# Two-layer hybrid transformer block with FFNs, attention, retention and gated-MLP branches

A Trainium2 kernel in Tile, and a series of changes to it. Each change is traced through the code, then its result is given.

The kernel streams weight pieces through `raw` and `hl` slots, splits each into a high and a low F32R part, and forms the weight products from F32R matmuls of these parts accumulated in PSUM. The PE runs in code order. The main generator emits projections, and `run_sides` inserts steps of norms, attention units, retention and other side generators when the matmul clock `clk` or an event in `ev` allows it. The Vector and Scalar engines evacuate PSUM, compute softmax and activations, and with the Pool engine prepare the next pieces; DMA queues load data, mirror halves of `KK` and fill halves of `QS` from `ql`. FFN evacuations that need the norm row `st["R"]` are held in `st["q"]` until it exists. Tracked dependencies and tagged slots order everything else.

## The inputs

The reference program's inputs, by name, type and shape:

~~~text
x: float32 [1, 256, 1024]
ffn1_norm: float32 [2, 1024]
ffn1_w1: float32 [2, 1024, 5632]
ffn1_w2: float32 [2, 2816, 1024]
mix_norm: float32 [2, 1024]
w_in: float32 [2, 1024, 3864]
gm_ln_g: float32 [2, 512]
gm_ln_b: float32 [2, 512]
gm_ws: float32 [2, 4, 128, 128]
gm_bs: float32 [2, 4, 128]
ret_gn_g: float32 [2, 512]
ret_gn_b: float32 [2, 512]
cmp_pos: float32 [2, 2, 32, 64]
cmp_w1: float32 [2, 2, 2048, 128]
cmp_w2: float32 [2, 2, 128, 64]
w_branch_out: float32 [2, 3, 512, 1024]
w_merge_gate: float32 [2, 1024, 3072]
b_merge_gate: float32 [2, 3072]
w_o: float32 [2, 1024, 1024]
ffn2_norm: float32 [2, 1024]
ffn2_w1: float32 [2, 1024, 5632]
ffn2_w2: float32 [2, 2816, 1024]
final_norm: float32 [1024]
~~~

## The kernel

This version passes the check below. Parts that the changes do not touch are left out, as marked.

~~~python
from contextlib import ExitStack
import concourse.bass as bass
import concourse.tile as tile
from concourse import mybir
from concourse._compat import with_exitstack
F32 = mybir.dt.float32
F32R = mybir.dt.float32r
AF = mybir.ActivationFunctionType
ALU = mybir.AluOpType
AX = mybir.AxisListType
L = 2
D = 1024
T = 256
FF = 2816
NJ = FF // 128
EPS = 1e-6
NEG = -1e30
GC = 0.7978845608028654
GS = 0.21145921592590802
W2_SPLIT = (8, 8, 6)
SLOT = 1024
AHEAD = 2
FFN_SPLIT = 7
MIX_SPLIT = 5
HID = (2, 4, 5, 7)
WIDE = 7
W1_WIDE = 1
W1_WIDE_END = 22
WARM = 12
WAIT_NORM = 3.0
WAIT_POW = 1.0
WAIT_FIRST = 16.0
WAIT_FOLD = 3.0
WAIT_CMP = 7.0
WAIT_COPY = 0.5
WAIT_SCORE = 4.5
WAIT_PT = 3.5
WAIT_CB = 8.0
WAIT_GN = 3.5
WAIT_LN = 6.0
WAIT_GMLP = 10.0
def _pieces():
    w1 = [(8, 128)] * (2 * NJ)
    w2 = [(k, 128) for k in W2_SPLIT] * 8
    win = [(8, 128)] * 4 + [(3, 280), (3, 280), (2, 280)] + [(8, 128)] * 12 + [(4, 256)] * 8 + [(8, 128)] * 8
    merge = [(8, 128)] * (24 + 8 + 4)
    return (w1 + w2 + win + merge + [(8, 128)] * 8 + w1 + w2) * L
# ... lines 48 to 66 left out
    out: bass.AP,
):
    nc = tc.nc
    PSUM = bass.MemoryType.PSUM
    const = ctx.enter_context(tc.tile_pool(name="const", bufs=1))
    ring = ctx.enter_context(tc.tile_pool(name="ring", bufs=1))
    act = ctx.enter_context(tc.tile_pool(name="act", bufs=1))
    ps = ctx.enter_context(tc.tile_pool(name="ps", bufs=1, space=PSUM))
    ctx.enter_context(tc.manual_schedule(engines={mybir.EngineType.PE}))
    uid = [0]
    def nm(s):
        uid[0] += 1
        return f"{s}_{uid[0]}"
    def ctile(shape, src, eng, name, bufs=1):
        t = const.tile(shape, F32, tag=name, name=nm(name), bufs=bufs)
        eng.dma_start(t, src)
        return t
    def s8(dt=F32R):
        return act.tile([128, 2, 4, 256], dt, tag="s8", name=nm("s8"), bufs=6)
    def flat8(dt=F32):
        t = s8(dt)
        return [t[:, i].rearrange("p a b -> p (a b)") for i in range(2)]
    def x16():
        return act.tile([128, 2, 8, 256], F32R, tag="xhl", name=nm("xhl"), bufs=2)
    def t2(tag="t2", bufs=6):
        return act.tile([128, 512], F32, tag=tag, name=nm(tag), bufs=bufs)
    def small(n, tag="small", bufs=22):
        return act.tile([128, n], F32, tag=tag, name=nm(tag), bufs=bufs)
    def pmm():
        return ps.tile([128, 512], F32, tag="mm", name=nm("mm"), bufs=2)
    def psc():
        return ps.tile([128, 512], F32, tag="sc", name=nm("sc"), bufs=3)
    def pso():
        return ps.tile([128, 512], F32, tag="o", name=nm("o"), bufs=1)
    def pms():
        return ps.tile([128, 512], F32, tag="ms", name=nm("ms"), bufs=2)
    V = nc.vector
    S = nc.scalar
    G = nc.gpsimd
    clk = [0.0]
    sides = []
    def mm(o, lhsT, rhs, start, stop):
        nc.tensor.matmul(o, lhsT=lhsT, rhs=rhs, start=start, stop=stop)
        n = 1
        for d in rhs.shape[1:]:
            n *= d
        if lhsT.dtype == F32R:
            clk[0] += max(n / 2400.0, 0.107) + 0.0025
        else:
            clk[0] += max(4 * n / 2400.0, 0.214)
    def transpose(o, i):
        nc.tensor.transpose(o, i, ident)
        clk[0] += 0.109
    class Side:
        def __init__(self, gen):
            self.gen, self.wake, self.done = gen, clk[0], False
        def ready(self):
            w_ = self.wake
            return w_() if callable(w_) else clk[0] >= w_
        def step(self):
            try:
                d = next(self.gen)
                self.wake = d if callable(d) else clk[0] + d
            except StopIteration:
                self.done = True
                sides.remove(self)
    def side(gen):
        sd = Side(gen)
        sd.kind = gen.__name__
        sides.append(sd)
        return sd
    def run_sides():
        for sd in list(sides):
            if not sd.done and sd.ready():
                sd.step()
    def finish(cond, *kinds):
        while not cond():
            n = 0
            for sd in list(sides):
                if cond():
                    return
                if not sd.done and (not kinds or sd.kind in kinds) and (not callable(sd.wake) or sd.wake()):
                    sd.step()
                    n += 1
            assert n
# ... lines 152 to 155 left out
    def issue(cuts=1, between=None):
        kn, n = specs[len(queue)]
        raw = ring.tile([128, SLOT], F32, tag="raw", name=nm("raw"), bufs=3)
        hl = ring.tile([128, 2, SLOT], F32R, tag="hl", name=nm("hl"), bufs=4)
# ... lines 160 to 163 left out
        for c in range(cuts):
            if between:
                between(c)
            s_ = slice(c * m // cuts, (c + 1) * m // cuts)
            nc.sync.dma_start(raw[:, s_], src[:, s_])
            S.copy(hi[:, s_], raw[:, s_])
            cut = m if cuts > 1 else (kn * pool_lo[0] // 8) * n
            for e, a, b in ((V, s_.start, min(cut, s_.stop)), (G, max(cut, s_.start), s_.stop)):
                if a < b:
                    e.tensor_tensor(out=lo[:, a:b], in0=raw[:, a:b], in1=hi[:, a:b].bitcast(F32), op=ALU.subtract)
        w3 = hl[:, :, :m].rearrange("p c (k n) -> p c k n", n=n)
        queue.append([w3[:, :, k] for k in range(kn)])
    used = [0]
    def piece(kn, n, cuts=1, between=None, ahead=AHEAD):
        if between:
            issue(cuts, between)
        i = used[0]
        while len(queue) < len(specs) and len(queue) <= i + ahead:
            issue({1: 4, 2: 2}.get(len(queue), 1))
        used[0] += 1
        assert specs[i] == (kn, n)
        r, queue[i] = queue[i], None
        return r
    def mm_feat(o, wk, ak, first, last):
        n = len(wk)
        for i in range(n):
            wh, wl = wk[i][:, 0], wk[i][:, 1]
            ah, al = ak[i][:, 0], ak[i][:, 1]
            mm(o, lhsT=wh, rhs=ah, start=first and i == 0, stop=False)
            mm(o, lhsT=wh, rhs=al, start=False, stop=False)
            mm(o, lhsT=wl, rhs=ah, start=False, stop=last and i == n - 1)
            yield
    def mm_wide(o, wk, ak, first, last):
        n = len(wk)
        for i in range(n):
            mm(o.rearrange("p (a b) -> p a b", a=2), lhsT=wk[i][:, 0], rhs=ak[i], start=first and i == 0, stop=False)
            mm(o[:, 0:256], lhsT=wk[i][:, 1], rhs=ak[i][:, 0], start=False, stop=last and i == n - 1)
            yield
    def mm_pair(os_, wks, ak):
        n = len(ak)
        for i0, i1 in ((0, n - 2), (n - 2, n)):
            for o, wk in zip(os_, wks):
                yield from mm_feat(o, wk[i0:i1], ak[i0:i1], i0 == 0, i1 == n)
    def mm_tok(o, wk, ak, half, first, last):
        n = len(wk)
        t = slice(half * 128, half * 128 + 128)
        for i in range(n):
            wh, wl = wk[i][:, 0], wk[i][:, 1]
            ah, al = ak[i][:, 0], ak[i][:, 1]
            mm(o, lhsT=ah[:, t], rhs=wh, start=first and i == 0, stop=False)
            mm(o, lhsT=ah[:, t], rhs=wl, start=False, stop=False)
            mm(o, lhsT=al[:, t], rhs=wh, start=False, stop=last and i == n - 1)
            yield
    C = {}
    BF = mybir.dt.bfloat16
    g_norm = const.tile([128, 7, 8], F32, tag="gnorm", name="gnorm")
    nc.scalar.dma_start(g_norm, norms)
    xall = const.tile([128, 8, 256], F32, tag="x", name="x")
    xs = [xall[:, k] for k in range(8)]
    ones = const.tile([128, 128], F32, tag="ones", name="ones")
    G.memset(ones, 1.0)
    mhalf = const.tile([128, 4], F32, tag="mhalf", name="mhalf")
    G.memset(mhalf, -0.5)
    S.activation(mhalf[:, 2:4], mhalf[:, 0:2], AF.Copy)
    def warm(n):
        wp = pso()
        for i in range(n):
            nc.tensor.matmul(wp[:, 0:128], lhsT=ones, rhs=ones, start=True, stop=True)
    warm(WARM)
    def norm_begin(i):
        st = {"i": i, "n": 0, "q": []}
        if i < 6:
            hl = x16()
            st["h"], st["l"] = hl[:, 0], hl[:, 1]
            st["a"] = [hl[:, :, k] for k in range(8)]
        st["acc"] = act.tile([128, 256], F32, tag="acc", name=nm("acc"), bufs=1)
        return st
    def norm_tile(st, k, late=False):
        if st["i"] < 6:
            g = g_norm[:, st["i"], k:k + 1]
            S.activation(st["h"][:, k], xs[k], AF.Copy, scale=g)
            V.scalar_tensor_tensor(st["l"][:, k], xs[k], g, st["h"][:, k].bitcast(F32), op0=ALU.mult, op1=ALU.subtract)
        if late:
            return
        square(st, k)
    def square(st, k):
        last = st["n"] == 7 and st["i"] > 0
        if st["n"] == 0:
            G.tensor_tensor(out=st["acc"], in0=xs[k], in1=xs[k], op=ALU.mult)
        else:
            q = act.tile([128, 256], F32, tag="sq", name=nm("sq"), bufs=2)
            if last and st["i"] < 6:
                S.activation(q, xs[k], AF.Square)
            else:
                (V if last else G).tensor_tensor(out=q, in0=xs[k], in1=xs[k], op=ALU.mult)
            if last and st["i"] == 6:
                st["sq"] = q
            else:
                (V if last else G).tensor_tensor(out=st["acc"], in0=st["acc"], in1=q, op=ALU.add)
        st["n"] += 1
    def norm_col(st):
        p = pms()
        parts = [st["acc"]] + ([st["sq"]] if "sq" in st else [])
        for h in range(2):
            for n, t in enumerate(parts):
                mm(p[:, h:h + 1], lhsT=t[:, h * 128:h * 128 + 128], rhs=ones[:, 0:1], start=n == 0, stop=n == len(parts) - 1)
        c = small(2, "col", 2)
        V.tensor_scalar(c, p[:, 0:2], 1.0 / D, EPS, op0=ALU.mult, op1=ALU.add)
        r = small(2, "rcol", 2)
        G.tensor_tensor(out=r, in0=c, in1=mhalf[:, 0:2], op=ALU.pow)
        return r
    def norm_end(st, d0=WAIT_NORM, d1=WAIT_POW):
# ... lines 276 to 282 left out
        if st["i"] < 6:
            st["R"] = act.tile([128, 256], F32, tag="R", name=nm("R"), bufs=2)
# ... lines 285 to 287 left out
    def when_scaled(st, f):
        if "R" in st:
            f()
        else:
            st["q"].append(f)
    def scaled(st):
        return lambda: "R" in st
    def x_update(d, p, nst):
        for i in range(0, p.shape[-1], 256):
            V.scalar_tensor_tensor(xs[d], p[:, i:i + 256], 0.5, xs[d], op0=ALU.mult, op1=ALU.add)
        norm_tile(nst, d)
    def ffn(st, nxt, first=False, load=None):
        hs = []
        t4 = []
        def evac(j, p):
            R2 = st["R"][:, None, :].to_broadcast([128, 2, 256])
            if j % 4 == 0:
                t4[:] = [s8()]
            h4, l4 = t4[0][:, 0], t4[0][:, 1]
            t, u = t2(), t2()
            t3 = t.rearrange("p (a b) -> p a b", a=2)
            if isinstance(p, list):
                for n in range(2):
                    S.copy(t3[:, n], p[n][:, 256:512])
                    V.tensor_tensor(out=t3[:, n], in0=p[n][:, 0:256], in1=t3[:, n], op=ALU.add)
                V.tensor_tensor(out=t3, in0=t3, in1=R2, op=ALU.mult)
            elif isinstance(p, tuple):
                for n in range(2):
                    V.tensor_tensor(out=t3[:, n], in0=p[n][:, 0:256], in1=st["R"], op=ALU.mult)
            else:
                V.tensor_tensor(out=t3, in0=p.rearrange("p (a b) -> p a b", a=2), in1=R2, op=ALU.mult)
            S.activation(u[:, 0:256], t[:, 0:256], AF.Silu)
            V.tensor_tensor(out=u[:, 256:512], in0=u[:, 0:256], in1=t[:, 256:512], op=ALU.mult)
            S.copy(h4[:, j % 4], u[:, 256:512])
            V.tensor_tensor(out=l4[:, j % 4], in0=u[:, 256:512], in1=h4[:, j % 4].bitcast(F32), op=ALU.subtract)
            hs.append(t4[0][:, :, j % 4])
        for j in range(NJ):
            if j == 4:
                pool_lo[0] = FFN_SPLIT
                if load is not None:
                    side(loads(load))
            wide = W1_WIDE <= j < W1_WIDE_END if not first else 4 <= j < W1_WIDE_END
            p = [pmm(), psc()] if wide else pmm() if j % 2 == 0 else psc()
            if wide:
                for half in range(2):
                    yield from mm_wide(p[half], piece(8, 128), st["a"], True, True)
                when_scaled(st, lambda j=j, p=p: evac(j, p))
                continue
            if j == 0 and not first:
                wks = [piece(8, 128), piece(8, 128)]
                p = (p, psc())
                yield from mm_pair([p[0][:, 0:256], p[1][:, 0:256]], wks, st["a"])
            for half in range(2):
                if j == 0 and not first:
                    break
                if first and j == 0 and half == 0:
                    def xload(c):
                        nc.sync.dma_start(xall[:, 2 * c:2 * c + 2], x[:, 2 * c:2 * c + 2])
                        for k in (2 * c, 2 * c + 1):
                            norm_tile(st, k, True)
                    wk = piece(8, 128, 4, xload)
                    for k in range(8):
                        square(st, k)
                else:
                    wk = piece(8, 128)
                yield from mm_feat(p[:, half * 256:half * 256 + 256], wk, st["a"], True, True)
            when_scaled(st, lambda j=j, p=p: evac(j, p))
        if len(hs) < NJ:
            finish(scaled(st))
        pool_lo[0] = 8
        nst = norm_begin(nxt)
        for d in range(8):
            p = pmm()
            f, o = (mm_wide, p) if d < WIDE else (mm_feat, p[:, 0:256])
            k = 0
            for n in W2_SPLIT:
                wk = piece(n, 128)
                yield from f(o, wk, hs[k:k + n], k == 0, k + n == NJ)
                k += n
# ... lines 367 to 369 left out
    def gelu2(z, o, n):
        q = t2()[:, :n]
        S.activation(q, z, AF.Square, scale=GS)
        V.scalar_tensor_tensor(q, q, 1.0, z, op0=ALU.add, op1=ALU.mult)
        S.activation(q, q, AF.Tanh, scale=GC)
        V.scalar_tensor_tensor(o, q, 1.0, z, op0=ALU.add, op1=ALU.mult)
    P = {}
    def loads(l):
        yield 0.0
        if l == 0:
            C["alibi"] = const.tile([128, 8, 256], BF, tag="alibi", name="alibi")
            tmp = s8(F32)
            for i in range(2):
                nc.sync.dma_start(tmp[:, i], c_alibi[:, 4 * i:4 * i + 4])
# ... lines 384 to 391 left out
        for g in range(4):
            G.tensor_tensor(out=P["wt"][:, g], in0=P["wt"][:, g], in1=tri, op=ALU.mult)
        P["w2c"] = ctile([128, 192], cw2[:, l], nc.sync, "w2c")
        P["pos"] = ctile([128, 2, 16], cpos[:, l], nc.sync, "pos")
        P["gnc"] = ctile([128, 2, 4], gn[:, l], nc.sync, "gnc")
        P["bm"] = ctile([128, 24], bmg[:, l], nc.sync, "bm")
        V.tensor_scalar(P["bm"], P["bm"], 0.5, None, op0=ALU.mult)
    def mixer(l, st, nxt):
# ... lines 400 to 403 left out
        QT = x16()
        QS = QT[:, 0].rearrange("p (g j) t -> p g j t", g=2)
        tb = s8(F32).rearrange("p i a b -> p (i a) b")
        QZa = tb[:, 0:4].rearrange("p (b v) t -> p b v t", b=2)
        QZ = [QZa[:, b] for b in range(2)]
        kTr = [tb[:, 4], tb[:, 5]]
        vr = [tb[:, 6:8].rearrange("p a b -> p (a b)"), t2("vr2", 1)]
        for z in QZ:
            G.memset(z[0:64, 1], 0.0)
            G.memset(z[64:128, 0], 0.0)
        dd, AT0 = flat8()
        AT1, sg = flat8()
        vls, gus = flat8()
        yns = dd.rearrange("p (i a) -> p i a", i=2)
        dd = dd.rearrange("p (i v t) -> p i v t", i=2, v=2)
        sg = sg.rearrange("p (h t) -> p h t", h=4)
        ATs = [AT0, AT1]
        VZ = [QT[:, 1, 4 * i:4 * i + 4].rearrange("p a b -> p (a b)").rearrange("p (k b c d) -> p k b c d", k=2, b=2, c=4) for i in range(2)]
        for z in VZ:
            G.memset(z.bitcast(F32)[:, :, :, 1:3], 0.0)
        KK = act.tile([128, 2, 2, 528], F32R, tag="ks", name=nm("ks"), bufs=1)
        G.memset(KK.bitcast(F32)[:, :, :, 0:16], 0.0)
        KS = [KK[:, 0], KK[:, 1]]
        HX = act.tile([128, 4, 2, 16], F32, tag="hx", name=nm("hx"), bufs=1)
        G.memset(HX, 0.0)
        VC = t2("vc", 1).rearrange("p (j c) -> p j c", j=4)
        yh, yl, yt, ms = {}, {}, {}, []
        ev = set()
        def new_y(b):
            yt[b] = s8()
            yh[b], yl[b] = yt[b][:, 0], yt[b][:, 1]
        new_y(1)
        def has(*names):
            return lambda: all(n in ev for n in names)
        def mirror(lo, hi):
            yield WAIT_COPY
            f = KK.bitcast(F32)
            nc.sync.dma_start(f[64:128, :, 0, lo:hi], f[0:64, :, 0, lo:hi])
            nc.sync.dma_start(f[0:64, :, 1, lo:hi], f[64:128, :, 1, lo:hi])
            ev.add(f"k{lo}")
        def split_k(src, lo, hi):
            for v in range(2):
                s_ = slice(v * 64, v * 64 + 64)
                S.copy(KS[0][s_, v, lo:hi], src(v)[s_])
                V.tensor_tensor(out=KS[1][s_, v, lo:hi], in0=src(v)[s_], in1=KS[0][s_, v, lo:hi].bitcast(F32), op=ALU.subtract)
            side(mirror(lo, hi))
        cT = t2()
        def compress():
            hid = []
            yield has("cT")
            c3 = cT.rearrange("p (i t) -> p i t", i=2)
            for v in range(2):
                nc.sync.dma_start(dd[0:64, :, v], c3[v * 64:v * 64 + 64])
                nc.sync.dma_start(dd[64:128, :, v, 0:255], c3[v * 64:v * 64 + 64, :, 1:256])
            for i in range(2):
                X = t2()[:, 0:480]
# ... lines 460 to 465 left out
                Xk = X.rearrange("p (k n) -> p k n", n=30)
                S.copy(Xs[i][:, :, 0], Xk)
                V.tensor_tensor(out=Xs[i][:, :, 1], in0=Xk, in1=Xs[i][:, :, 0].bitcast(F32), op=ALU.subtract)
            for i in range(2):
                yield has(f"c1{i}")
                pc = t2()[:, 0:256]
                S.copy(pc[0:60], pcs[i][0:60, 0:256])
                yield WAIT_FOLD
# ... lines 474 to 495 left out
        def hidden(n):
            i, hf = n // 2, n % 2
            if hf == 0:
                pcs.append(pms())
            wk = piece(8, 128)
            for k in range(8):
                mm(pcs[i][0:60, 0:256].rearrange("p (c n) -> p c n", c=2), lhsT=Xs[i][:, 8 * hf + k].rearrange("p c n -> p (c n)"), rhs=wk[k],
                   start=hf == 0 and k == 0, stop=hf == 1 and k == 7)
                yield
            if hf:
                ev.add(f"c1{i}")
        gate = []
        os, scs = {}, {}
        def unit(qt, g):
            qs = slice(qt * 128, qt * 128 + 128)
            nk = 128 * (qt + 1)
            if g == 0:
                scs[qt] = act.tile([128, 128], F32, tag="scc", name=nm("scc"), bufs=2)
# ... lines 514 to 516 left out
            for j in range(4):
# ... lines 518 to 520 left out
                if qt == 0:
                    p = psc()
                    for i in range(2):
                        mm(p[:, 0:288].rearrange("p (b n) -> p b n", b=2), lhsT=q_, rhs=KS[i][:, g, 0:512].rearrange("p (b n) -> p b n", b=2)[:, :, 0:144],
                           start=i == 0, stop=i == 1)
                    sv = [p[:, 16:144], p[:, 160:288]]
                else:
                    p, p2 = psc(), psc()
                    for i in range(2):
                        mm(p[:, 0:272], lhsT=q_, rhs=KS[i][:, g, 0:272], start=i == 0, stop=i == 1)
                    for i in range(2):
                        mm(p2[:, 0:256], lhsT=q_, rhs=KS[i][:, g, 272:528], start=i == 0, stop=i == 1)
                    sv = [p[:, 16:272], p2[:, 0:256]]
                Pt = act.tile([128, 2, 256], F32, tag="P", name=nm("P"), bufs=5)
                mx = small(2)
                sm = small(2)
                for b in range(2):
                    V.tensor_tensor_reduce(out=Pt[:, b, 0:nk], in0=sv[b], in1=alibi[:, g * 4 + j, 256 - nk:256], scale=1.0,
# ... lines 539 to 541 left out
                for b in range(2):
                    S.activation(Pt[:, b, 0:nk], Pt[:, b, 0:nk], AF.Exp, bias=mx[:, b:b + 1], accum_out=sm[:, b:b + 1])
                cf = small(2)
                V.reciprocal(cf, sm)
                V.tensor_tensor(out=cf, in0=cf, in1=gate[qt][:, g * 4 + j, 1:3], op=ALU.mult)
                V.tensor_scalar(Pt[:, 0, 0:nk], Pt[:, 0, 0:nk], cf[:, 0:1], None, op0=ALU.mult)
                S.activation(Pt[:, 1, 0:nk], Pt[:, 1, 0:nk], AF.Copy, scale=cf[:, 1:2])
                Ps.append(Pt)
                yield WAIT_SCORE
            ev.add(f"s{qt}{g}")
            yield 2.5
            if g == 0:
                if qt == 1:
                    yield has("yc0")
                os[qt] = pso()
            o = os[qt]
            banks = [(b, kb) for b in range(2) for kb in range(qt + 1)]
            PT = {}
            def pv(n):
                b, kb = banks[n]
                ph, pl = PT.pop(n)
                vh, vl_ = (VZ[i][:, kb, b, 2 * g:2 * g + 2].rearrange("p c d -> p (c d)") for i in range(2))
                mm(o, lhsT=vh, rhs=ph, start=g == 0 and n == 0, stop=False)
                mm(o, lhsT=vl_, rhs=ph, start=False, stop=False)
                mm(o, lhsT=vh, rhs=pl, start=False, stop=False)
            for n, (b, kb) in enumerate(banks):
                pt = psc()
                for j in range(4):
                    transpose(pt[:, j * 128:j * 128 + 128], Ps[j][:, b, kb * 128:kb * 128 + 128])
                ph = act.tile([128, 512], F32R, tag="ph", name=nm("ph"), bufs=2)
                pl = act.tile([128, 512], F32R, tag="pl", name=nm("pl"), bufs=1)
                S.copy(ph, pt)
                V.tensor_tensor(out=pl, in0=pt, in1=ph.bitcast(F32), op=ALU.subtract)
                PT[n] = (ph, pl)
                if n == len(banks) - 1:
                    ev.add(f"t{qt}{g}")
                yield WAIT_PT
                pv(n)
            ev.add(f"u{qt}{g}")
        def cmp_branch(qt):
            yield has(f"s{qt}0", f"s{qt}1")
            sc = scs[qt]
            s3 = sc.rearrange("p (h n) -> p h n", n=16)
            mx = small(8)
            V.tensor_reduce(out=mx, in_=s3, axis=AX.X, op=ALU.max)
            V.tensor_tensor(out=s3, in0=s3, in1=mx[:, :, None].to_broadcast([128, 8, 16]), op=ALU.subtract)
            S.activation(sc, sc, AF.Exp)
            yield 2.0
            V.tensor_tensor(out=sc, in0=sc, in1=ccmp[:, 1, qt].rearrange("p j g n -> p (j g n)"), op=ALU.mult)
            sm = small(8)
            V.tensor_reduce(out=sm, in_=s3, axis=AX.X, op=ALU.add)
            V.tensor_scalar(sm, sm, 1e-30, None, op0=ALU.max)
            V.reciprocal(sm, sm)
            V.tensor_tensor(out=sm.rearrange("p (j g) -> p g j", g=2), in0=sm.rearrange("p (j g) -> p g j", g=2),
                            in1=gate[qt][:, :, 0].rearrange("p (g j) -> p g j", g=2), op=ALU.mult)
            V.tensor_tensor(out=s3, in0=s3, in1=sm[:, :, None].to_broadcast([128, 8, 16]), op=ALU.mult)
            yield WAIT_CB
            p = pms()
            transpose(p[:, 0:128], sc)
            ct = act.tile([128, 128], F32, tag="sct", name=nm("sct"), bufs=1)
            S.copy(ct, p[:, 0:128])
            yield 3.0
            yield has(f"u{qt}0", f"u{qt}1", "yalloc")
            o = os[qt]
            for j in range(4):
                mm(o[:, j * 128:j * 128 + 128], lhsT=VC[:, j], rhs=ct, start=False, stop=j == 3)
            qs = slice(qt * 128, qt * 128 + 128)
            o3 = o.rearrange("p (j t) -> p j t", j=4)
            S.copy(yh[2][:, :, qs], o3)
            V.tensor_tensor(out=yl[2][:, :, qs], in0=o3, in1=yh[2][:, :, qs].bitcast(F32), op=ALU.subtract)
            ev.add(f"yc{qt}")
        def attention():
            yield has("cmp", "q", "k0", "k16", "v")
            yield 4.0
            for qt in range(2):
                for g in range(2):
                    side(unit(qt, g))
                    yield has(f"s{qt}{g}")
                side(cmp_branch(qt))
        def retention():
            yield has("qr", "kr")
            yield 2.0
            AT = []
            for b in range(2):
                for jb in range(2):
                    ni = 256 - 128 * jb
                    p = pms()
                    p3 = p[:, 0:2 * ni].rearrange("p (h i) -> p h i", h=2)
                    mm(p3, lhsT=kTr[b][:, jb * 128:jb * 128 + 128], rhs=QZ[b][:, :, jb * 128:256], start=True, stop=True)
                    A3 = ATs[b][:, 512 * jb:512 * jb + 2 * ni].rearrange("p (h i) -> p h i", h=2)
                    V.tensor_tensor(out=A3, in0=p3, in1=decay[:, 2 * b:2 * b + 2, 0:ni], op=ALU.mult)
                    AT.append(A3)
                    yield 2.5
            yield has("vr", "cmp")
            yield 1.5
            for it in range(2):
                o = pms()
                for h in range(4):
                    for jb in range(it + 1):
                        mm(o[:, h * 128:h * 128 + 128], lhsT=AT[2 * (h // 2) + jb][:, h % 2, (it - jb) * 128:(it - jb) * 128 + 128],
                           rhs=vr[jb][:, h * 128:h * 128 + 128], start=jb == 0, stop=jb == it)
                stt = small(24, "bn", 2)
                mv = small(8)
                mv3 = mv.rearrange("p (h c) -> p h c", c=2)
                for h in range(4):
                    V.bn_stats(stt[:, h * 6:h * 6 + 6], o[:, h * 128:h * 128 + 128])
                    V.bn_aggr(mv3[:, h], stt[:, h * 6:h * 6 + 6])
                rs = small(8)
                V.tensor_scalar(rs[:, 0:4], mv3[:, :, 1], EPS, None, op0=ALU.add)
                G.tensor_tensor(out=rs[:, 4:8], in0=rs[:, 0:4], in1=mhalf, op=ALU.pow)
                yn = yns[:, it]
                yield WAIT_GN
                for h in range(4):
                    V.tensor_scalar(yn[:, h * 128:h * 128 + 128], o[:, h * 128:h * 128 + 128], mv3[:, h, 0:1], rs[:, 4 + h:5 + h],
                                    op0=ALU.subtract, op1=ALU.mult)
            yield 7.0
            yield has("sg")
            yield 2.0
            for it in range(2):
                yn = yns[:, it]
                p = pms()
                y = t2()
                ts_ = slice(it * 128, it * 128 + 128)
                for h in range(4):
                    hs = slice(h * 128, h * 128 + 128)
# ... lines 667 to 680 left out
        def gv_evac(c):
            def f(p):
                for h in range(2):
                    S.activation(vls[:, 512 * h + c * 256:512 * h + c * 256 + 256], p[:, h * 256:h * 256 + 256], AF.Copy, scale=st["r"][:, h:h + 1])
                if c:
                    side(gv_norm())
            return f
# ... lines 688 to 726 left out
        side(retention())
        def feat(n, f, pair=False, after=None):
            for j in range(0, n, 2):
                p = pmm()
                if pair:
                    p = (p[:, 0:256], psc()[:, 0:256])
                    wks = [piece(8, 128), piece(8, 128)]
                    yield from mm_pair(p, wks, a)
                    when_scaled(st, lambda p=p: f(0, p))
                    return
                else:
                    for i in range(2):
                        wk = piece(8, 128)
                        yield from mm_feat(p[:, i * 256:i * 256 + 256], wk, a, True, True)
                        if after is not None and after + j + i in HID:
                            yield from hidden(HID.index(after + j + i))
                when_scaled(st, lambda j=j, p=p: f(j, p.rearrange("p (a b) -> p a b", a=2)))
        def R2():
            return st["R"][:, None, :].to_broadcast([128, 2, 256])
        def tok(cuts, n, f):
            if n > 256:
                ps_ = [psc(), pmm()]
                k = 0
                for m in cuts:
                    wk = piece(m, n)
                    for i in range(m):
                        for h in range(2):
                            yield from mm_tok(ps_[h][:, 0:n], wk[i:i + 1], a[k:k + 1], h, k == 0, k == 7)
                        k += 1
                for h in range(2):
                    when_scaled(st, lambda h=h: f(h, ps_[h]))
            else:
                wk = []
                for i, m in enumerate(cuts):
                    wk += piece(m, n, ahead=min(AHEAD, 3 - i))
                p = pmm()
                for h in range(2):
                    yield from mm_tok(p[:, h * n:h * n + n], wk, a, h, True, True)
                when_scaled(st, lambda: f(p))
        def f_c(i, o):
            for n in range(2):
                V.tensor_tensor(out=cT[:, n * 256:n * 256 + 256], in0=o[n], in1=st["R"], op=ALU.mult)
            ev.add("cT")
        def f_qr(j, o):
            for v in range(2):
                s_ = slice(v * 64, v * 64 + 64)
                V.tensor_tensor(out=QZa[s_, :, v], in0=o[s_], in1=R2()[s_], op=ALU.mult)
            ev.add("qr")
        def f_k(j, o):
            kf = t2()
            V.tensor_tensor(out=kf.rearrange("p (a b) -> p a b", a=2), in0=o, in1=R2(), op=ALU.mult)
            split_k(lambda v: kf, 16, 528)
        def f_v(h, p):
            t = t2()
            S.activation(t[:, 0:280], p[:, 0:280], AF.Copy, scale=st["r"][:, h:h + 1])
            t4 = t[:, 0:256].rearrange("p (b c d) -> p b c d", b=2, c=2)
            for b in range(2):
                S.copy(VZ[0][:, h, b, 0:4:3], t4[:, b])
                V.tensor_tensor(out=VZ[1][:, h, b, 0:4:3], in0=t4[:, b], in1=VZ[0][:, h, b, 0:4:3].bitcast(F32), op=ALU.subtract)
            gt = small(24, "gate", 2)
            S.activation(gt, t[:, 256:280], AF.Tanh, scale=0.5)
            V.tensor_scalar(gt, gt, 0.5, 0.5, op0=ALU.mult, op1=ALU.add)
            gate.append(gt.rearrange("p (h b) -> p h b", b=3))
            if h:
                ev.add("v")
        def f_q(j, o):
            qf = t2()
            q3 = qf.rearrange("p (a b) -> p a b", a=2)
            V.scalar_tensor_tensor(q3, o, 0.125, R2(), op0=ALU.mult, op1=ALU.mult)
            ql = act.tile([128, 2, 256], F32R, tag="ql", name=nm("ql"), bufs=1)
            for v in range(2):
                s_ = slice(v * 64, v * 64 + 64)
                S.copy(QS[s_, v, j:j + 2], q3[s_])
                V.tensor_tensor(out=ql[s_], in0=q3[s_], in1=QS[s_, v, j:j + 2].bitcast(F32), op=ALU.subtract)
            f = QS.bitcast(F32)
            nc.sync.dma_start(f[64:128, 0, j:j + 2], ql.bitcast(F32)[0:64])
            nc.sync.dma_start(f[0:64, 1, j:j + 2], ql.bitcast(F32)[64:128])
            if j == 2:
                ev.add("q")
        def f_kr(b, o):
            V.tensor_tensor(out=tb[:, 4:6], in0=o, in1=R2(), op=ALU.mult)
            ev.add("kr")
        def f_vr(c):
            def f(p):
                for h in range(2):
                    S.activation(vr[h][:, c * 256:c * 256 + 256], p[:, h * 256:h * 256 + 256], AF.Copy, scale=st["r"][:, h:h + 1])
                if c:
                    ev.add("vr")
            return f
        def f_g(j, o):
            z, t = t2(), t2()
            V.tensor_tensor(out=z.rearrange("p (a b) -> p a b", a=2), in0=o, in1=R2(), op=ALU.mult)
            S.activation(t, z, AF.Tanh, scale=0.5)
            V.scalar_tensor_tensor(sg[:, j:j + 2].rearrange("p a b -> p (a b)"), t, 1.0, z, op0=ALU.add, op1=ALU.mult)
            if j == 2:
                ev.add("sg")
        def f_u(g, o):
            z = t2()
            V.tensor_tensor(out=z.rearrange("p (a b) -> p a b", a=2), in0=o, in1=R2(), op=ALU.mult)
            gu = gus[:, 256 * g:256 * g + 512]
            gelu2(z, gu, 512)
            side(gmlp(g, gu[:, 0:256]))
            side(gmlp(g + 1, gu[:, 256:512]))
        yield from feat(2, f_c, True)
        yield from feat(2, f_k)
        yield from tok((3, 3, 2), 280, f_v)
        pool_lo[0] = MIX_SPLIT
        yield from feat(4, f_q, after=0)
        yield from feat(2, f_qr, after=4)
        yield from feat(2, f_kr, after=6)
        for c in range(2):
            yield from tok((4, 4), 256, gv_evac(c))
        for c in range(2):
            yield from tok((4, 4), 256, f_vr(c))
        yield from feat(4, f_u)
        yield from feat(4, f_g)
        def gates(idx):
            p = pmm()
            for n, i in enumerate(idx):
                wk = piece(8, 128)
                yield from mm_feat(p[:, n * 256:n * 256 + 256], wk, a, True, True)
            t = t2("tg", 2)
            V.tensor_tensor(out=t.rearrange("p (a b) -> p a b", a=2), in0=p.rearrange("p (a b) -> p a b", a=2), in1=R2(), op=ALU.mult)
            for n, i in enumerate(idx):
                h = t[:, n * 256:n * 256 + 256]
                S.activation(h, h, AF.Tanh, scale=0.5, bias=bm[:, i:i + 1])
            return t
        def outs(pairs, wks, alloc=pmm):
            p = alloc()
            for n, (b, d) in enumerate(pairs):
                yield from mm_feat(p[:, n * 256:n * 256 + 256], wks[n], [yt[b][:, :, k] for k in range(4)], True, True)
            return p
        mv_ = []
        t_prev = yield from gates((0, 8))
        for d in range(8):
            if d < 7:
                t_next = yield from gates((d + 1, d + 9))
            if d == 0:
                finish(has("ya0", "ya1", "ya2", "ya3", "yb"), "retention", "gmlp", "gv_norm")
                mv_.extend(m.rearrange("p a b -> p (a b)") for m in ms)
            wk = piece(8, 128)
# ... lines 868 to 874 left out
        def split_mix(d, n):
            src = mv_[d // 4][:, d % 4 * 256:(d % 4 + n) * 256]
            h = mx_["h"][:, d:d + n].rearrange("p a b -> p (a b)")
            S.copy(h, src)
            V.tensor_tensor(out=mx_["l"][:, d:d + n].rearrange("p a b -> p (a b)"), in0=src, in1=h.bitcast(F32), op=ALU.subtract)
# ... lines 880 to 921 left out
    def drive(gen):
        while True:
            try:
                next(gen)
            except StopIteration as e:
                return e.value
            run_sides()
    def first_norm(st):
        yield 0.0
        nc.sync.dma_start(sq3, c_sq)
        yield from norm_end(st, WAIT_FIRST, 2.5)
    st = norm_begin(0)
    sq3 = const.tile([128, 2, 128], F32, tag="sq3", name="sq3")
    ident, tri = sq3[:, 0, :], sq3[:, 1, :]
    fold = const.tile([128, 30], F32, tag="fold", name="fold")
# ... lines 937 to 954 left out
    def put(m, kn):
        n = m.shape[1]
        for k in range(0, m.shape[0], kn * 128):
            b = m[k:k + kn * 128].reshape(-1, 128, n)
            parts.append(b.transpose(1, 0, 2).reshape(-1))
    def put_w2(m):
        for d in range(8):
            k = 0
            for n in W2_SPLIT:
                put(m[k * 128:(k + n) * 128, d * 128:(d + 1) * 128], n)
                k += n
    def put_w1(m):
        for j in range(NJ):
            put(m[:, j * 128:(j + 1) * 128], 8)
            put(m[:, FF + j * 128:FF + (j + 1) * 128], 8)
# ... lines 970 to 994 left out
        def put_gate(c):
            put(a["w_merge_gate"][l][:, c * 128:c * 128 + 128], 8)
# ... lines 997 to 1054 left out
_ORDER = ["w", "x", "norms", "gn", "bmg", "lnp", "bs", "wst", "cw2", "cpos", "c_sq", "c_alibi", "c_decay", "c_cmp", "c_vm"]
def kernel(**inputs):
# ... lines 1057 to 1062 left out
    for name in _ORDER:
        v = laid[name]
        arrays[f"in_{name}_dram"] = v
        args.append(nc.dram_tensor(f"in_{name}_dram", v.shape, mybir.dt.from_np(v.dtype), kind="ExternalInput").ap())
    args.append(nc.dram_tensor("out_0_dram", (128, 8, T), F32, kind="ExternalOutput").ap())
# ... lines 1068 to 1073 left out
~~~

## The check

Each version is built for the chip and then run in the instruction-level simulator with its race detector on. The run must end, and the outputs must be finite and agree with the reference within bounds. A version can fail by a data race (a PSUM bank conflict among them), a semaphore race, a deadlock, NaN or inf, wrong values, a read of memory that it has not written, or a refusal by the build. The simulator fills memory that was never written with NaN and refuses most reads of bytes that still belong to an earlier tile. Tile gives a tile its slot at its first write; tiles of one tag take their slots in the order in which the code first writes them, while other ready work may be reordered; a deadlock over slots is found when the kernel is built.

## Change 1, to the kernel above

~~~diff
--- before.py
+++ after.py
@@ -26,10 +26,10 @@
 WIDE = 7
 W1_WIDE = 1
 W1_WIDE_END = 22
-WARM = 12
+WARM = 11
 WAIT_NORM = 3.0
 WAIT_POW = 1.0
-WAIT_FIRST = 16.0
+WAIT_FIRST = 16.5
 WAIT_FOLD = 3.0
 WAIT_CMP = 7.0
 WAIT_COPY = 0.5
@@ -73,6 +73,7 @@
     act = ctx.enter_context(tc.tile_pool(name="act", bufs=1))
     ps = ctx.enter_context(tc.tile_pool(name="ps", bufs=1, space=PSUM))
     ctx.enter_context(tc.manual_schedule(engines={mybir.EngineType.PE}))
+    const.tile([128, 24], F32, tag="align", name="align")
     uid = [0]
     def nm(s):
         uid[0] += 1
@@ -90,7 +91,7 @@
         return act.tile([128, 2, 8, 256], F32R, tag="xhl", name=nm("xhl"), bufs=2)
     def t2(tag="t2", bufs=6):
         return act.tile([128, 512], F32, tag=tag, name=nm(tag), bufs=bufs)
-    def small(n, tag="small", bufs=22):
+    def small(n, tag="small", bufs=19):
         return act.tile([128, n], F32, tag=tag, name=nm(tag), bufs=bufs)
     def pmm():
         return ps.tile([128, 512], F32, tag="mm", name=nm("mm"), bufs=2)
@@ -193,6 +194,14 @@
             mm(o, lhsT=wh, rhs=al, start=False, stop=False)
             mm(o, lhsT=wl, rhs=ah, start=False, stop=last and i == n - 1)
             yield
+    def mm_chunks(o, wk, ak):
+        for c in range(4):
+            for j, (cw, ca) in enumerate(((0, 0), (0, 1), (1, 0))):
+                for k in (2 * c, 2 * c + 1):
+                    mm(o, lhsT=wk[k][:, cw], rhs=ak[k][:, ca], start=k == 0 and j == 0, stop=k == 7 and j == 2)
+            yield
+    def gate_pool(t):
+        G.tensor_copy(small(1), t.bitcast(F32)[:, 0:1])
     def mm_wide(o, wk, ak, first, last):
         n = len(wk)
         for i in range(n):
@@ -346,10 +355,12 @@
                         for k in (2 * c, 2 * c + 1):
                             norm_tile(st, k, True)
                     wk = piece(8, 128, 4, xload)
+                    gate_pool(queue[2][7][:, 1])
                     for k in range(8):
                         square(st, k)
-                else:
-                    wk = piece(8, 128)
+                    yield from mm_chunks(p[:, 0:256], wk, st["a"])
+                    continue
+                wk = piece(8, 128)
                 yield from mm_feat(p[:, half * 256:half * 256 + 256], wk, st["a"], True, True)
             when_scaled(st, lambda j=j, p=p: evac(j, p))
         if len(hs) < NJ:
~~~

This change splits the first FFN piece's matmuls into chunks through `mm_chunks`, puts a Pool copy from `queue[2]` ahead of the squares through `gate_pool`, adds an `align` tile, cuts `small` to 19 slots and retunes `WARM` and `WAIT_FIRST`. Two things are to be checked: whether `queue[2]` is issued and its low half produced without waiting on `gate_pool`, and whether 19 `small` slots suffice in first-write order.

At `j == 0`, `piece(8, 128, 4, xload)` issues entry 0 and then continues while `len(queue) <= i + ahead`, which is 2. Entries 0, 1 and 2 exist when it returns, and only `queue[0]` becomes `None`. Entry 2 has two cuts, so `cut = m` and the Vector engine subtracts its whole low half. The three entries take three of three `raw` and three of four `hl` slots. None of this reads a Pool result of `gate_pool`, so the copy waits on it and never the reverse.

The tile of `gate_pool` has no reader. In the printed lines `mx`, `sm` and `cf` are last read before the next yield; only `mv` and `rs` of `retention` cross `yield WAIT_GN`. In code order these hold at most five at once, against 19 slots.

`mm_chunks` yields every six matmuls of 0.1095, so `first_norm` begins its 16.5 at `clk` 1.314. With `norm_col`'s 0.428 and the 2.5, its waits end at 20.9955. The yield at 21.12 still precedes the first matmul of `j == 4`.

Verdict: it passes the check.

Result: the version passed the check.

## Change 2, to the kernel above

This one passes the check and is taken as given; a later change starts from it.

~~~diff
--- before.py
+++ after.py
@@ -26,7 +26,6 @@
 WIDE = 7
 W1_WIDE = 1
 W1_WIDE_END = 22
-WARM = 12
 WAIT_NORM = 3.0
 WAIT_POW = 1.0
 WAIT_FIRST = 16.0
@@ -35,6 +34,8 @@
 WAIT_COPY = 0.5
 WAIT_SCORE = 4.5
 WAIT_PT = 3.5
+WAIT_VR = 3.5
+WAIT_P = (2.5, 4.5, 2.5, 2.5)
 WAIT_CB = 8.0
 WAIT_GN = 3.5
 WAIT_LN = 6.0
@@ -73,6 +74,7 @@
     act = ctx.enter_context(tc.tile_pool(name="act", bufs=1))
     ps = ctx.enter_context(tc.tile_pool(name="ps", bufs=1, space=PSUM))
     ctx.enter_context(tc.manual_schedule(engines={mybir.EngineType.PE}))
+    const.tile([128, 24], F32, tag="align", name="align")
     uid = [0]
     def nm(s):
         uid[0] += 1
@@ -90,7 +92,7 @@
         return act.tile([128, 2, 8, 256], F32R, tag="xhl", name=nm("xhl"), bufs=2)
     def t2(tag="t2", bufs=6):
         return act.tile([128, 512], F32, tag=tag, name=nm(tag), bufs=bufs)
-    def small(n, tag="small", bufs=22):
+    def small(n, tag="small", bufs=19):
         return act.tile([128, n], F32, tag=tag, name=nm(tag), bufs=bufs)
     def pmm():
         return ps.tile([128, 512], F32, tag="mm", name=nm("mm"), bufs=2)
@@ -225,11 +227,25 @@
     mhalf = const.tile([128, 4], F32, tag="mhalf", name="mhalf")
     G.memset(mhalf, -0.5)
     S.activation(mhalf[:, 2:4], mhalf[:, 0:2], AF.Copy)
-    def warm(n):
+    def warm():
         wp = pso()
-        for i in range(n):
+        z = s8()
+        zf = z.rearrange("p a b c -> p (a b c)")
+        V.memset(zf.bitcast(F32)[:, 0:1024], 0.5)
+        V.memset(zf.bitcast(F32)[:, 1024:2048], 0.5)
+        zb = act.tile([128, 1024], BF, tag="P", name=nm("zb"), bufs=5)
+        V.memset(zb, 0.5)
+        for i in range(6):
             nc.tensor.matmul(wp[:, 0:128], lhsT=ones, rhs=ones, start=True, stop=True)
-    warm(WARM)
+        for i in range(4):
+            nc.tensor.matmul(wp, lhsT=zf[:, 1024:1152], rhs=zf[:, 0:512], start=True, stop=True)
+        for i in range(4):
+            nc.tensor.matmul(wp, lhsT=zf[:, 1032:1160], rhs=zf[:, 8:520], start=True, stop=True)
+        for i in range(4):
+            nc.tensor.matmul(wp.rearrange("p (a b) -> p a b", a=2), lhsT=zf[:, 512:640], rhs=z[:, :, 0], start=True, stop=True)
+        for i in range(4):
+            nc.tensor.matmul(wp, lhsT=zb[:, 512:640], rhs=zb[:, 0:512], start=True, stop=True)
+    warm()
     def norm_begin(i):
         st = {"i": i, "n": 0, "q": []}
         if i < 6:
@@ -438,8 +454,8 @@
         def mirror(lo, hi):
             yield WAIT_COPY
             f = KK.bitcast(F32)
-            nc.sync.dma_start(f[64:128, :, 0, lo:hi], f[0:64, :, 0, lo:hi])
-            nc.sync.dma_start(f[0:64, :, 1, lo:hi], f[64:128, :, 1, lo:hi])
+            G.dma_start(f[64:128, :, 0, lo:hi], f[0:64, :, 0, lo:hi])
+            G.dma_start(f[0:64, :, 1, lo:hi], f[64:128, :, 1, lo:hi])
             ev.add(f"k{lo}")
         def split_k(src, lo, hi):
             for v in range(2):
@@ -549,7 +565,7 @@
                 Ps.append(Pt)
                 yield WAIT_SCORE
             ev.add(f"s{qt}{g}")
-            yield 2.5
+            yield WAIT_P[2 * qt + g]
             if g == 0:
                 if qt == 1:
                     yield has("yc0")
@@ -633,7 +649,7 @@
                     AT.append(A3)
                     yield 2.5
             yield has("vr", "cmp")
-            yield 1.5
+            yield WAIT_VR
             for it in range(2):
                 o = pms()
                 for h in range(4):
@@ -799,8 +815,8 @@
                 S.copy(QS[s_, v, j:j + 2], q3[s_])
                 V.tensor_tensor(out=ql[s_], in0=q3[s_], in1=QS[s_, v, j:j + 2].bitcast(F32), op=ALU.subtract)
             f = QS.bitcast(F32)
-            nc.sync.dma_start(f[64:128, 0, j:j + 2], ql.bitcast(F32)[0:64])
-            nc.sync.dma_start(f[0:64, 1, j:j + 2], ql.bitcast(F32)[64:128])
+            G.dma_start(f[64:128, 0, j:j + 2], ql.bitcast(F32)[0:64])
+            G.dma_start(f[0:64, 1, j:j + 2], ql.bitcast(F32)[64:128])
             if j == 2:
                 ev.add("q")
         def f_kr(b, o):
@@ -830,10 +846,10 @@
         yield from feat(2, f_c, True)
         yield from feat(2, f_k)
         yield from tok((3, 3, 2), 280, f_v)
-        pool_lo[0] = MIX_SPLIT
         yield from feat(4, f_q, after=0)
         yield from feat(2, f_qr, after=4)
         yield from feat(2, f_kr, after=6)
+        pool_lo[0] = MIX_SPLIT
         for c in range(2):
             yield from tok((4, 4), 256, gv_evac(c))
         for c in range(2):
~~~

## Change 3, on top of change 2

~~~diff
--- before.py
+++ after.py
@@ -26,6 +26,7 @@
 WIDE = 7
 W1_WIDE = 1
 W1_WIDE_END = 22
+WARM = 12
 WAIT_NORM = 3.0
 WAIT_POW = 1.0
 WAIT_FIRST = 16.0
@@ -34,8 +35,6 @@
 WAIT_COPY = 0.5
 WAIT_SCORE = 4.5
 WAIT_PT = 3.5
-WAIT_VR = 3.5
-WAIT_P = (2.5, 4.5, 2.5, 2.5)
 WAIT_CB = 8.0
 WAIT_GN = 3.5
 WAIT_LN = 6.0
@@ -74,7 +73,6 @@
     act = ctx.enter_context(tc.tile_pool(name="act", bufs=1))
     ps = ctx.enter_context(tc.tile_pool(name="ps", bufs=1, space=PSUM))
     ctx.enter_context(tc.manual_schedule(engines={mybir.EngineType.PE}))
-    const.tile([128, 24], F32, tag="align", name="align")
     uid = [0]
     def nm(s):
         uid[0] += 1
@@ -92,7 +90,7 @@
         return act.tile([128, 2, 8, 256], F32R, tag="xhl", name=nm("xhl"), bufs=2)
     def t2(tag="t2", bufs=6):
         return act.tile([128, 512], F32, tag=tag, name=nm(tag), bufs=bufs)
-    def small(n, tag="small", bufs=19):
+    def small(n, tag="small", bufs=22):
         return act.tile([128, n], F32, tag=tag, name=nm(tag), bufs=bufs)
     def pmm():
         return ps.tile([128, 512], F32, tag="mm", name=nm("mm"), bufs=2)
@@ -565,7 +563,7 @@
                 Ps.append(Pt)
                 yield WAIT_SCORE
             ev.add(f"s{qt}{g}")
-            yield WAIT_P[2 * qt + g]
+            yield 2.5
             if g == 0:
                 if qt == 1:
                     yield has("yc0")
@@ -649,7 +647,7 @@
                     AT.append(A3)
                     yield 2.5
             yield has("vr", "cmp")
-            yield WAIT_VR
+            yield 1.5
             for it in range(2):
                 o = pms()
                 for h in range(4):
@@ -815,8 +813,8 @@
                 S.copy(QS[s_, v, j:j + 2], q3[s_])
                 V.tensor_tensor(out=ql[s_], in0=q3[s_], in1=QS[s_, v, j:j + 2].bitcast(F32), op=ALU.subtract)
             f = QS.bitcast(F32)
-            G.dma_start(f[64:128, 0, j:j + 2], ql.bitcast(F32)[0:64])
-            G.dma_start(f[0:64, 1, j:j + 2], ql.bitcast(F32)[64:128])
+            nc.sync.dma_start(f[64:128, 0, j:j + 2], ql.bitcast(F32)[0:64])
+            nc.sync.dma_start(f[0:64, 1, j:j + 2], ql.bitcast(F32)[64:128])
             if j == 2:
                 ev.add("q")
         def f_kr(b, o):
@@ -846,10 +844,10 @@
         yield from feat(2, f_c, True)
         yield from feat(2, f_k)
         yield from tok((3, 3, 2), 280, f_v)
+        pool_lo[0] = MIX_SPLIT
         yield from feat(4, f_q, after=0)
         yield from feat(2, f_qr, after=4)
         yield from feat(2, f_kr, after=6)
-        pool_lo[0] = MIX_SPLIT
         for c in range(2):
             yield from tok((4, 4), 256, gv_evac(c))
         for c in range(2):
~~~

This change restores the earlier waits, 22 `small` slots, the `MIX_SPLIT` position and the sync-queue `QS` DMAs, removes `align`, and keeps the new `warm` and the Pool-queue `KK` DMAs. Two things are to be checked: whether the Pool-queue DMAs in `mirror` are ordered after `split_k` and before the score matmuls, and whether the PE order under the restored waits gives every tile a slot without a cycle.

`split_k` writes `KS[0]` and `KS[1]`, views of `KK`, on the Scalar and Vector engines, and only then registers `side(mirror(lo, hi))`. The Pool-queue copies read and write `KK.bitcast(F32)`, the same tile, so the dependency tracker makes them wait for those writes. One touches `v` 0 and the other `v` 1. `attention` waits for `k0` and `k16`, added after the copies are traced, so the score matmuls stand later and wait on them. The Trainium skill's DMA page says the full semaphore count of 16 means the data has landed, for a Pool-issued transfer too.

In the printed lines `clk` moves only in `mm` and `transpose`. The 22 matmuls of `warm` call `nc.tensor.matmul` directly, so `clk` is still 0 afterwards, and with these waits every side step falls where the kernel above puts it. There `first_norm` ends its waits near 19.68, before `j == 4` wants an `mm` slot. `wp`, `z` and `zb` hold one `o`, one `s8` and one `P` slot, and are released by matmuls at the head of the PE stream.

Verdict: it passes the check.

Result: the version passed the check.

## Change 4, on top of change 1

~~~diff
--- before.py
+++ after.py
@@ -29,7 +29,7 @@
 WARM = 11
 WAIT_NORM = 3.0
 WAIT_POW = 1.0
-WAIT_FIRST = 16.5
+WAIT_FIRST = 18.0
 WAIT_FOLD = 3.0
 WAIT_CMP = 7.0
 WAIT_COPY = 0.5
~~~

This change raises `WAIT_FIRST` from 16.5 to 18.0, so `first_norm` places its norm matmuls later in the PE order. Two things are to be checked: whether the matmuls that produce `st["R"]` precede the first matmul needing an `mm` or `sc` slot whose release depends on `st["R"]`, and whether the `evac` calls queued in `st["q"]` find their `s8` and `t2` slots once `st["R"]` exists.

The PE runs in code order, and `run_sides` steps a side with a timed wait only after a yield at which `clk` has reached its wake. A 256-column F32R matmul adds 0.1095. `mm_chunks` yields every six, so `first_norm` enters `norm_end(st, WAIT_FIRST, 2.5)` at 1.314 and wakes at 19.314. It is stepped at 19.38; `norm_col` adds 0.428, and the second wait runs to 22.31.

Steps `j` 0 to 3 hold 192 matmuls, 21.024, so with the 0.428 `j == 4` begins at 21.452. Its first `mm_wide` matmul stands ahead of the matmuls that turn `r` into `st["R"]`. It needs an `mm` slot. Both are held, by `p` of `j == 0` and of `j == 2`. Their only reader is `evac`, which needs `st["R"]`, whose matmuls stand behind the blocked one. The circle is closed.

The queued calls need one `s8` tile of six slots and two `t2` tiles each of six. That place would hold, but `st["R"]` never comes, so the build finds a deadlock.

Verdict: it deadlocks.

Result: the version deadlocked.

~~~text
DeadlockException: Deadlock detected!
Tile ks_1255_9011 (needed by I-9012, InstMemset from kernel.py::436) is waiting for a slot of tag 'ks' of pool 'act' (bufs=1); all of that tag's slots are held by ks_282_2080.
Tile hx_1256_9013 (needed by I-9014, InstMemset from kernel.py::439) is waiting for a slot of tag 'hx' of pool 'act' (bufs=1); all of that tag's slots are held by hx_283_2082.
Tile mm_39_413 (needed by I-421, InstMatmult from kernel.py::110) is waiting for a slot of tag 'mm' of pool 'ps' (bufs=2); all of that tag's slots are held by mm_26_288, mm_4_94.
Tile lng_1031_7403 (needed by I-7404, InstDMACopy from kernel.py::83) is waiting for a slot of tag 'lng' of pool 'const' (bufs=1); all of that tag's slots are held by lng_47_438.
[cut]
~~~

## Change 5, on top of change 1

~~~diff
--- before.py
+++ after.py
@@ -355,7 +355,7 @@
                         for k in (2 * c, 2 * c + 1):
                             norm_tile(st, k, True)
                     wk = piece(8, 128, 4, xload)
-                    gate_pool(queue[2][7][:, 1])
+                    gate_pool(queue[1][7][:, 1])
                     for k in range(8):
                         square(st, k)
                     yield from mm_chunks(p[:, 0:256], wk, st["a"])
@@ -429,9 +429,8 @@
         dd = dd.rearrange("p (i v t) -> p i v t", i=2, v=2)
         sg = sg.rearrange("p (h t) -> p h t", h=4)
         ATs = [AT0, AT1]
-        VZ = [QT[:, 1, 4 * i:4 * i + 4].rearrange("p a b -> p (a b)").rearrange("p (k b c d) -> p k b c d", k=2, b=2, c=4) for i in range(2)]
-        for z in VZ:
-            G.memset(z.bitcast(F32)[:, :, :, 1:3], 0.0)
+        VS = QT[:, 1, 0:4].rearrange("p a b -> p (a b)").rearrange("p (k b c d) -> p k b c d", k=2, b=2, c=4)
+        PL = [QT[:, 1, 4 + 2 * i:6 + 2 * i].rearrange("p a b -> p (a b)") for i in range(2)]
         KK = act.tile([128, 2, 2, 528], F32R, tag="ks", name=nm("ks"), bufs=1)
         G.memset(KK.bitcast(F32)[:, :, :, 0:16], 0.0)
         KS = [KK[:, 0], KK[:, 1]]
@@ -564,23 +563,24 @@
             if g == 0:
                 if qt == 1:
                     yield has("yc0")
-                os[qt] = pso()
-            o = os[qt]
+                os[qt] = act.tile([128, 512], F32, tag="ou", name=nm("ou"), bufs=1)
+            else:
+                yield has(f"u{qt}0")
+            o = pso()
             banks = [(b, kb) for b in range(2) for kb in range(qt + 1)]
             PT = {}
             def pv(n):
                 b, kb = banks[n]
                 ph, pl = PT.pop(n)
-                vh, vl_ = (VZ[i][:, kb, b, 2 * g:2 * g + 2].rearrange("p c d -> p (c d)") for i in range(2))
-                mm(o, lhsT=vh, rhs=ph, start=g == 0 and n == 0, stop=False)
-                mm(o, lhsT=vl_, rhs=ph, start=False, stop=False)
-                mm(o, lhsT=vh, rhs=pl, start=False, stop=False)
+                v2 = VS[:, kb, b, 2 * g:2 * g + 2].rearrange("p c d -> p (c d)")
+                mm(o, lhsT=v2, rhs=ph, start=n == 0, stop=False)
+                mm(o, lhsT=v2, rhs=pl, start=False, stop=n == len(banks) - 1)
             for n, (b, kb) in enumerate(banks):
                 pt = psc()
                 for j in range(4):
                     transpose(pt[:, j * 128:j * 128 + 128], Ps[j][:, b, kb * 128:kb * 128 + 128])
                 ph = act.tile([128, 512], F32R, tag="ph", name=nm("ph"), bufs=2)
-                pl = act.tile([128, 512], F32R, tag="pl", name=nm("pl"), bufs=1)
+                pl = PL[n % 2]
                 S.copy(ph, pt)
                 V.tensor_tensor(out=pl, in0=pt, in1=ph.bitcast(F32), op=ALU.subtract)
                 PT[n] = (ph, pl)
@@ -613,9 +613,10 @@
             S.copy(ct, p[:, 0:128])
             yield 3.0
             yield has(f"u{qt}0", f"u{qt}1", "yalloc")
-            o = os[qt]
+            o, p = os[qt], pms()
             for j in range(4):
-                mm(o[:, j * 128:j * 128 + 128], lhsT=VC[:, j], rhs=ct, start=False, stop=j == 3)
+                mm(p[:, j * 128:j * 128 + 128], lhsT=VC[:, j], rhs=ct, start=True, stop=True)
+            V.tensor_tensor(out=o, in0=o, in1=p, op=ALU.add)
             qs = slice(qt * 128, qt * 128 + 128)
             o3 = o.rearrange("p (j t) -> p j t", j=4)
             S.copy(yh[2][:, :, qs], o3)
@@ -792,8 +793,8 @@
             S.activation(t[:, 0:280], p[:, 0:280], AF.Copy, scale=st["r"][:, h:h + 1])
             t4 = t[:, 0:256].rearrange("p (b c d) -> p b c d", b=2, c=2)
             for b in range(2):
-                S.copy(VZ[0][:, h, b, 0:4:3], t4[:, b])
-                V.tensor_tensor(out=VZ[1][:, h, b, 0:4:3], in0=t4[:, b], in1=VZ[0][:, h, b, 0:4:3].bitcast(F32), op=ALU.subtract)
+                S.copy(VS[:, h, b, 0:4:3], t4[:, b])
+                V.tensor_tensor(out=VS[:, h, b, 1:3], in0=t4[:, b], in1=VS[:, h, b, 0:4:3].bitcast(F32), op=ALU.subtract)
             gt = small(24, "gate", 2)
             S.activation(gt, t[:, 256:280], AF.Tanh, scale=0.5)
             V.tensor_scalar(gt, gt, 0.5, 0.5, op0=ALU.mult, op1=ALU.add)
~~~

This change packs the high and low parts of V into `VS`, keeps `pl` in `PL`, gives each unit its own PSUM `o`, makes `os[qt]` an SBUF tile, and points `gate_pool` at `queue[1]`. Two things are to be checked: whether each `PL` buffer is rewritten only after `pv` has read it, and whether `os[qt]` holds both units' summed high and low products before `cmp_branch` reads it.

`PL` has two buffers, chosen by `n % 2`. In each bank the unit writes `pl`, yields `WAIT_PT` and emits `pv(n)` before bank `n + 1` begins, so a buffer is rewritten two banks after its read was emitted, and the dependency tracker holds the write behind that read. Units do not overlap there: `g == 1` waits for `u{qt}0`, and `qt == 1` waits for `yc0`. This place holds.

`os[qt]` is now an `act` tile of tag `ou`. `pv` accumulates into `o = pso()`, a separate PSUM tile. `v2` pairs a high and a low part, so `o` holds their products in different partition halves. After the last `pv(n)` the next line is `ev.add(f"u{qt}{g}")`: no line adds the halves or copies `o` into `os[qt]`.

`cmp_branch(0)` passes `has` on `u00` and `u01`, takes `o` from `os[qt]`, and runs `V.tensor_tensor(out=o, in0=o, in1=p, op=ALU.add)`. That instruction is the first to touch the tile, and it reads `in0` before anything has written it. On a chip it would add leftover bytes.

Verdict: it reads memory that it has not written, or goes out of bounds.

Result: the version read memory that it had not written, or went out of bounds.

~~~text
RuntimeError: Attempt to read data for sbuf tensor ou_447_3276 (id: 373) accessed memory that's uninitialized
~~~
